# A change to a kernel

A Trainium2 kernel in raw Bass. Each change is traced through the code before it is run; then its result is given, and at the end why.

## The inputs

From the reference program:

~~~python
D_MODEL = 1024
BATCH = 1
SEQ = 256
DEPTH = 4
CTX_LEN = 256
GRID_W = 64
N_MIXERS = 3
EPS = 1e-6
NA_HEADS = 16
NA_HEAD_DIM = D_MODEL // NA_HEADS
NA_KH = 8
NA_KW = 16
NA_SCALE = NA_HEAD_DIM ** -0.5
RET_HEADS = 4
RET_QK_DIM = D_MODEL // RET_HEADS
RET_V_DIM = 2 * D_MODEL // RET_HEADS
RET_CHUNK = 128
ROPE_BASE = 10000.0
CONV_WIDTH = 31
FFN_HIDDEN = 2816
FFN_CONV_WIDTH = 3
N_NA_LAYERS = (DEPTH + 2) // 3
N_RET_LAYERS = (DEPTH + 1) // 3
N_CONV_LAYERS = DEPTH // 3
kernel_name = 'hybrid_na_retnet_conformer_dit'
F32 = jnp.float32
_drawn_inputs = setup_inputs
def setup_inputs(seed: int = 0) -> dict:
    key = jax.random.key(seed)
    ks = iter(jax.random.split(key, 48))
    D = D_MODEL
    def nrm(shape, scale):
        return jax.random.normal(next(ks), shape, F32) * scale
    base_logit = jnp.log(jnp.power(2.0, 5.0 + jnp.arange(RET_HEADS, dtype=F32)) - 1.0)
    return {
        'x': nrm((BATCH, SEQ, D), 1.0),
        'c': nrm((BATCH, D), 1.0),
        'ctx': nrm((BATCH, CTX_LEN, D), 1.0),
        'c_ctx': nrm((D,), 1.0),
        'ada_w': nrm((DEPTH, D, 6 * D), D ** -0.5),
        'ada_b': nrm((DEPTH, 6 * D), 0.02),
        'norm_mix': 1.0 + nrm((DEPTH, D), 0.1),
        'norm_ffn': 1.0 + nrm((DEPTH, D), 0.1),
        'na_w_qkv': nrm((N_NA_LAYERS, D, 3 * D), D ** -0.5),
        'na_w_o': nrm((N_NA_LAYERS, D, D), D ** -0.5),
        'na_q_gain': 1.0 + nrm((N_NA_LAYERS, NA_HEAD_DIM), 0.1),
        'na_k_gain': 1.0 + nrm((N_NA_LAYERS, NA_HEAD_DIM), 0.1),
        'na_rpb': nrm((N_NA_LAYERS, NA_HEADS, 2 * NA_KH - 1, 2 * NA_KW - 1), 0.1),
        'ret_w_q': nrm((N_RET_LAYERS, D, RET_HEADS * RET_QK_DIM), D ** -0.5),
        'ret_w_k': nrm((N_RET_LAYERS, D, RET_HEADS * RET_QK_DIM), D ** -0.5),
        'ret_w_v': nrm((N_RET_LAYERS, D, RET_HEADS * RET_V_DIM), D ** -0.5),
        'ret_w_g': nrm((N_RET_LAYERS, D, RET_HEADS * RET_V_DIM), D ** -0.5),
        'ret_w_o': nrm((N_RET_LAYERS, RET_HEADS * RET_V_DIM, D), (RET_HEADS * RET_V_DIM) ** -0.5),
        'ret_gn_gain': 1.0 + nrm((N_RET_LAYERS, RET_HEADS * RET_V_DIM), 0.1),
        'ret_decay_logit': base_logit + nrm((N_RET_LAYERS, 2, RET_HEADS), 0.1),
        'cv_w_pw1': nrm((N_CONV_LAYERS, D, 2 * D), D ** -0.5),
        'cv_b_pw1': nrm((N_CONV_LAYERS, 2 * D), 0.02),
        'cv_w_dw': nrm((N_CONV_LAYERS, CONV_WIDTH, D), CONV_WIDTH ** -0.5),
        'cv_b_dw': nrm((N_CONV_LAYERS, D), 0.02),
        'cv_ln_g': 1.0 + nrm((N_CONV_LAYERS, D), 0.1),
        'cv_ln_b': nrm((N_CONV_LAYERS, D), 0.02),
        'cv_w_pw2': nrm((N_CONV_LAYERS, D, D), D ** -0.5),
        'cv_b_pw2': nrm((N_CONV_LAYERS, D), 0.02),
        'ffn_w_up': nrm((DEPTH, D, 2 * FFN_HIDDEN), D ** -0.5),
        'ffn_w_dw': nrm((DEPTH, FFN_CONV_WIDTH, FFN_HIDDEN), FFN_CONV_WIDTH ** -0.5),
        'ffn_b_dw': nrm((DEPTH, FFN_HIDDEN), 0.02),
        'ffn_w_down': nrm((DEPTH, FFN_HIDDEN, D), FFN_HIDDEN ** -0.5),
    }
def setup_inputs(seed=0):
    import zlib
    import numpy as np
    out = dict(_drawn_inputs(seed))
    spreads = {}
    factors = {'na_q_gain': 4.091,
     'na_k_gain': 4.361,
     'na_rpb': 8.0,
     'cv_b_pw1': 8.0,
     'cv_b_dw': 8.0,
     'cv_ln_b': 8.0,
     'cv_b_pw2': 6.909,
     'ffn_b_dw': 3.375}
    for name, (base, spread) in spreads.items():
        noise = np.random.default_rng([zlib.crc32(name.encode()), seed]).standard_normal(out[name].shape)
        drawn = base * np.exp(spread * noise) if base else spread * noise
        out[name] = __import__('jax').numpy.asarray(drawn.astype(out[name].dtype))
    for name, factor in factors.items():
        out[name] = (out[name] * factor).astype(out[name].dtype)
    return out
~~~

## The kernel

This version passes the check below. Parts that the changes do not touch are left out, as marked.

~~~python
from contextlib import ExitStack
import numpy as np
import concourse.bass as bass
from concourse import mybir
F32 = mybir.dt.float32
F32R = mybir.dt.float32r
ALU = mybir.AluOpType
ACT = mybir.ActivationFunctionType
AX = mybir.AxisListType.X
P = 128
D = 1024
C = D // P
CTX = 256
SEQ = 256
T = CTX + SEQ
TB = T // P
# ... lines 17 to 20 left out
CT = slice(0, CTX)
XT = slice(CTX, T)
# ... lines 23 to 41 left out
FC = FFN_H // P
DOWN = (8, 8, 6)
SLOTS = 4
# ... lines 45 to 49 left out
FIRST_BANKS = (5, 6, 6, 4)
ADA_QK = 4
ADA_FIRST = ADA_START + ADA_QK
# ... lines 53 to 63 stand in the diff
FAR = 1e30
class Step:
    def __init__(self, first, per=0, i=0):
        self.first, self.per, self.i = first, per, i
        self.slot = first % SLOTS
        self.n = first + per * i
        self.lap = first // SLOTS + (per // SLOTS) * i
    def ahead(self, k):
        return Step(self.first + k, self.per, self.i)
def plan():
    group, tile, ready, cond = 0, 0, 0, 0
    layers = []
    for layer in range(DEPTH):
        p = {"mix": group, "mix_tile": tile, "mix_ready": ready}
        ready += 2 * C
        if layer % 3 == 0:
# ... lines 80 to 83 left out
            group, tile = p["o"] + 8, tile + 32
        elif layer % 3 == 1:
# ... lines 86 to 88 left out
            group, tile = p["o"] + 16, tile + 56
        else:
# ... lines 91 to 93 left out
            group, tile = p["o"] + 8, tile + 24
# ... lines 95 to 106 left out
        group, tile = p["down"] + C * len(DOWN), tile + 2 * FC + C
# ... lines 108 to 110 left out
class Heads:
    def __init__(self, layer):
        self.last = layer == DEPTH - 1
        self.blocks = (2, 3) if self.last else (0, 1, 2, 3)
        self.units = [(i, par, b) for i in range(C) for b in self.blocks for par in range(2)]
        self.n = len(self.units)
# ... lines 117 to 129 stand in the diff
        return sum(b < 2 for _, _, b in self.units[:n + 1])
def bodies(engine, count, unroll=False):
    if unroll:
        yield from range(count)
    else:
        with engine.Fori(0, count) as i:
            yield i
# ... lines 137 to 141 left out
def build(nc, x, ada, weights, ada_in, ada_bias, gain, na_gain, rpb, na_mask, rope, decay, dist, gn_gain,
# ... lines 143 to 145 left out
    with ctx:
        def sb(name, shape, dt=F32):
            return ctx.enter_context(nc.sbuf_tensor(name, shape, dt))
        def sem(name):
            return ctx.enter_context(nc.semaphore(name))
        X = sb("X", [P, C, T])
        Hhi = sb("Hhi", [P, C, T], F32R)
        Hlo = sb("Hlo", [P, C, T], F32R)
# ... lines 154 to 159 left out
        hb = sb("hb", [P, 2, T])
# ... lines 161 to 192 left out
        def region(*tensors):
            with ExitStack() as stack:
                return [stack.enter_context(nc.sbuf_tensor(n, s, dt)) for n, s, dt in tensors]
# ... lines 196 to 198 left out
        ada_raw, = region(("ada_raw", [P, 16, GROUP], F32))
        Ghi, Glo = region(("Ghi", [P, FC, T], F32R), ("Glo", [P, FC, T], F32R))
        _, first_squares = region(("first_skip", [P, 16 * GROUP], F32), ("first_squares", [P, C, T], F32))
        rows = hb[:, 0, :]
        cfull = hb[:, 1, 0:2 * C].rearrange("p (c s) -> p c s", s=2)
        _, ada_ring = region(("ada_skip", [P, MIXER], F32), ("ada_ring", [P, 4, GROUP], F32))
# ... lines 205 to 210 stand in the diff
        rel = rel_flat[:, CTX:].rearrange("p (h a k) -> p h a k", h=NA_HEADS, a=6)
        _, narrow_pT = region(
            ("narrow_skip", [P, 2 * C * T + TB * D + CTX + NA_HEADS * 6 * GRID_W + 2 * TB * CTX], F32),
            ("narrow_pT", [P, 2, 2, CTX], F32))
        _, rel_in = region(("na_qk", [P, 2 * C * T], F32), ("rel_in", [P, NA_HEADS // 2 * 6, GRID_W], F32))
        _, na_sq, na_root = region(("na_skip", [P, 2 * C * T + TB * D + CTX + NA_HEADS * 6 * GRID_W], F32),
# ... lines 217 to 230 left out
        U, Uhi, Ulo, odd, Wc, glu_s, Dhi, Dlo, w_hi, w_lo, one_d, pooled, products = region(
            ("U", [P, 2, 2, CTX + 2 * CONV_PAD], F32), ("Uhi", [P, 2, 2, CTX + 2 * CONV_PAD], F32R),
            ("Ulo", [P, 2, 2, CTX + 2 * CONV_PAD], F32R), ("odd", [P, 2, T], F32), ("Wc", [P, C, T], F32),
            ("glu_s", [P, 2, T], F32), ("Dhi", [P, 2, PE_TAPS, P], F32R), ("Dlo", [P, 2, PE_TAPS, P], F32R),
            ("w_hi", [P, C, PE_TAPS], F32R), ("w_lo", [P, C, PE_TAPS], F32R), ("one_d", [P, P], F32),
            ("pooled", [P, 2, T], F32), ("products", [P, PRODUCTS, T], F32))
        bank = [ctx.enter_context(nc.psum_tensor(f"bank{b}", [P, 512], F32)) for b in range(8)]
        first_ada = [sem(f"first_ada{s}") for s in range(16)]
# ... lines 239 to 244 stand in the diff
        cond_weighed = sem("cond_weighed")
        cond_scaled = sem("cond_scaled")
        cond_summed = sem("cond_summed")
# ... lines 248 to 253 left out
        lo_split = sem("lo_split")
        weights_used = sem("weights_used")
        tile_free = sem("tile_free")
# ... lines 257 to 279 left out
        h_hi = sem("h_hi")
        h_ready = sem("h_ready")
# ... lines 282 to 292 left out
        wide_copied = sem("wide_copied")
# ... lines 294 to 350 left out
        FREE0 = 4
# ... lines 352 to 396 left out
        def _(sp):
# ... lines 398 to 418 left out
            for layer, p in enumerate(layers):
# ... lines 420 to 423 left out
                done = SLOTS * (ADA_QK - 1) if layer == 0 else 0
# ... lines 425 to 432 left out
        def _(pool):
# ... lines 434 to 456 left out
            def pairs_staged(layer):
# ... lines 458 to 462 left out
                for half in range(2):
                    if half:
                        pool.wait_ge(rel_ready, 2 * j + 1)
                    for par in range(2):
                        for a in range(6):
                            at = (j * NA_HEADS + some * half) * RPB_H * RPB_W + (a + 5 - par) * RPB_W - 48
                            src = bass.AP(rpb.tensor, at, [[1, GRID_W], [RPB_H * RPB_W, some], [1, GRID_W]])
                            dst = rel_in[:, :, :].rearrange("p (h a) k -> p h a k", a=6)
# ... lines 471 to 502 left out
                    out_tile = p["mix_tile"] + 24
# ... lines 504 to 520 left out
                    out_tile = p["mix_tile"] + 48
# ... lines 522 to 542 left out
                    out_tile = p["mix_tile"] + 16
# ... lines 544 to 551 left out
        def _(pe):
            t = nc.tensor
            def idle_products(count, b=7):
                for n in range(count):
                    t.transpose(bank[b][:, 0:P], ident[:, :], ident[:, :])
# ... lines 557 to 560 left out
            def three_moving(dst, st, w, hi, lo, start, stop):
                t.matmul(dst, hi, Whi[:, st.slot, w], start=start, stop=False)
                t.matmul(dst, lo, Whi[:, st.slot, w], start=False, stop=False)
                return t.matmul(dst, hi, Wlo[:, st.slot, w], start=False, stop=stop)
            def tile(index, static, groups, hi, lo, tok, ready=None):
                pe.wait_ge(tile_free, index + 1)
                dst, k, count = bank[static % 4], 0, sum(n for _, n in groups)
                for st, n in groups:
                    pe.wait_ge(lo_split, st.n + 1)
                    for q in range(n):
                        if ready:
                            pe.wait_ge(ready[0], ready[1] + k + 1)
                        last = three(dst[:, tok], st, slice(P * q, P * q + P), hi[:, k, tok], lo[:, k, tok],
                                     k == 0, k == count - 1)
                        k += 1
                    last.then_inc(weights_used, 1)
# ... lines 577 to 614 left out
            def last_halves(index, tiles, groups, hi, lo, r):
                for m in tiles:
                    pe.wait_ge(tile_free, index + m + 1)
                    k, count = 0, sum(n for _, n in groups[m])
                    for st, n in groups[m]:
                        pe.wait_ge(lo_split, st.n + 1)
                        for q in range(n):
                            last = three(bank[m][:, CT], st, slice(P * q, P * q + P), hi[:, k, CT], lo[:, k, CT],
                                         k == 0, k == count - 1)
                            k += 1
                    last.then_inc(ctx_made, 1)
                done = 0
                for m in tiles:
                    k = 0
                    for st, n in groups[m]:
                        for q in range(n):
                            if done == 5:
                                norm_sum(r, CT)
                            if done == 10:
                                norm_spread(r, CT)
                            last = three(bank[9 - m][:, XT], st, slice(P * q, P * q + P), hi[:, k, XT],
                                         lo[:, k, XT], k == 0, k == count - 1)
                            k, done = k + 1, done + 1
                        last.then_inc(weights_used, 1)
# ... lines 639 to 652 left out
            def norm_sum(r, tok):
                pe.wait_ge(sum_step, sum_first(r + 1) - (2 if tok == CT and HALVED[r] == 2 else 0))
# ... lines 655 to 663 left out
            def first_norm_sum():
                for n, (done, c) in enumerate(((first_added, 3), (first_added_too, 7))):
                    pe.wait_ge(done, 3)
# ... lines 667 to 680 left out
            def first_tile(step, m, chunks):
                pe.wait_ge(lo_split, step.n + 1)
                for k in chunks:
                    pe.wait_ge(h_ready, 2 * k + 2)
                    last = three(bank[m][:, :], step, slice(P * k, P * k + P), Hhi[:, k, :], Hlo[:, k, :],
                                 k == 0, k == C - 1)
                    if k == C - 1:
                        last.then_inc(weights_used, 1)
            def first_tiles(p, steps):
                pe.wait_ge(tile_free, p["mix_tile"] + 4)
# ... lines 691 to 709 left out
            def tokens_major(first, count, tile0):
                for i, peeled_off in peeled(pe, count // 2):
                    for y in range(2):
                        for b in range(TB):
                            if not peeled_off:
                                pe.wait_ge(tile_free, tile0 + b + 1 + TB * (y - 1) + 2 * TB * i)
                            elif V_BANKS[y][b] < 4:
                                pe.wait_ge(tile_free, tile0 + V_BANKS[y][b] + 1)
                        for quarter in range(4):
                            st = Step(first + 4 * y + quarter, 8, i)
                            pe.wait_ge(lo_split, st.n + 1)
                            for q in range(2):
                                k = 2 * quarter + q
                                for b in range(TB):
                                    tk = slice(P * b, P * b + P)
# ... lines 725 to 730 stand in the diff
                qk0 = 2 * C * j
                def head_sum(k_static, k, tok):
                    pe.wait_ge(qk_squared, qk0 + k + 1)
                    t.matmul(bank[4 + k_static % 2][:, tok], one_head[:, :], na_sq[:, k_static % 2, tok],
                             start=True, stop=True).then_inc(qk_summed, 1)
                for nth, tok in ((0, ALL), (1, XT if last_layer else ALL)):
                    for i, first in ((0, True), (1, False)) if layer == 0 else peeled(pe, 2):
# ... lines 738 to 749 left out
                            three_tiles(p["mix_tile"], steps[:3], p["mix_ready"], 2 * layer)
# ... lines 751 to 753 left out
                                tile(p["mix_tile"] + k, m, [(steps[m], C)], Hhi, Hlo, tok)
# ... lines 755 to 757 left out
                                ada_slice(n)
                            if layer == 0 and n < ADA_QK and m == 3:
                                ada_cols(ADA_START + n)
# ... lines 761 to 768 stand in the diff
                    half = slice(64 * par, 64 * par + 64)
                    if n >= 4:
                        pe.wait_ge(exped, h.u0 + n - 3)
# ... lines 772 to 778 left out
                def turn(n):
                    i, par, b = h.units[n]
# ... lines 781 to 789 left out
                    last.then_inc(p_turned, 1)
                def attend(n):
                    i, stream = h.ends[n]
                    copies(n - 1)
# ... lines 794 to 829 stand in the diff
                        three_tiles(p["mix_tile"], [Step(p["mix"] + m) for m in range(3)], p["mix_ready"], 2)
                    for m in range(3 if first else 0, 4):
                        tile(p["mix_tile"] + m + 4 * i, m, [(Step(p["mix"] + m, 4, i), C)], Hhi, Hlo, ALL)
                tokens_major(p["v"], 4, p["mix_tile"] + 16)
                pe.wait_ge(rope_step, 17)
                def scores(h):
                    for kb in range(TB):
                        if h and kb < 3:
                            pe.wait_ge(weighted, 3 * (h - 1) + kb + 1)
                        elif h == 0 and kb in (0, 2):
                            pe.wait_ge(tile_free, FREE0 + p["mix_tile"] + (28 if kb == 0 else 29))
                        dst = bank[kb][:, :] if kb < 2 else bank[2][:, CTX * (kb - 2):CTX * (kb - 1)]
# ... lines 842 to 846 left out
                def mix_values(h):
                    for kb in range(TB):
                        pe.wait_ge(score_lo, 3 * h + min(kb, 2) + 1)
                        for b in range(0 if kb < 2 else 2, TB):
                            if h and kb == 0:
                                pe.wait_ge(gn_done, TB * (h - 1) + b + 1)
                            if h == 0 and kb == 0 and b == 0:
                                pe.wait_ge(tile_free, FREE0 + p["mix_tile"] + 32)
# ... lines 855 to 870 left out
                            tile(p["mix_tile"] + 32 + m, m, [(Step(p["g"] + m), C)], Hhi, Hlo, ALL)
                    mix_values(h)
                tile(p["mix_tile"] + 34, 2, [(Step(p["g"] + 2), C)], Hhi, Hlo, ALL)
# ... lines 874 to 882 left out
                        tile(p["mix_tile"] + 32 + m + 4 * i, m, [(Step(p["g"] + m, 4, i), C)], Hhi, Hlo, ALL)
                groups = [[(Step(p["o"] + 2 * m), 8), (Step(p["o"] + 2 * m + 1), 8)] for m in range(C)]
                for m in range(C - 1):
                    tile(p["mix_tile"] + 48 + m, m, groups[m], Yhi, Ylo, ALL,
                         (tile_free, FREE0 + p["mix_tile"] + 32) if m == 0 else None)
                last_halves(p["mix_tile"] + 52, (3,), groups[4:], Yhi, Ylo, 3)
            def conv(p):
# ... lines 890 to 892 left out
                        three_tiles(p["mix_tile"], steps + [steps[1].ahead(1)], p["mix_ready"], 4)
                    else:
                        for m in range(1 if c == 1 else 0, 2):
                            tile(p["mix_tile"] + 2 * c + m, 2 * c + m, [(steps[m], C)], Hhi, Hlo, ALL)
                def taps_of(c):
# ... lines 898 to 902 left out
                    for n, tap in enumerate(pe_taps):
                        window = slice(tap, tap + CTX)
                        hi, lo = Uhi[:, k, :, window], Ulo[:, k, :, window]
                        dst = bank[6 + k][:, :].rearrange("p (s n) -> p s n", s=2)
# ... lines 907 to 947 left out
                groups = [[(Step(p["o"] + m), C)] for m in range(C)]
                for i, first in ((0, True), (1, False)):
                    if first:
                        two_tiles(p["mix_tile"] + 16, [Step(p["o"] + m) for m in range(2)], ALL, p["o_ready"])
                    for m in range(2 if first else 0, 4 if first else 2):
                        tile(p["mix_tile"] + 16 + m + 4 * i, m, groups[m if first else 4 + m], Hhi, Hlo, ALL)
                last_halves(p["mix_tile"] + 20, (2, 3), groups[4:], Hhi, Hlo, 5)
            def ffn(layer, p):
# ... lines 956 to 972 left out
                groups = [[(Step(p["down"] + 3 * m + q), DOWN[q]) for q in range(3)] for m in range(C)]
# ... lines 974 to 1004 left out
        def _(act):
            a = nc.scalar
            def split_group(st):
                act.wait_ge(raw_loaded[st.slot], 16 * (st.lap + 1))
                a.activation(Whi[:, st.slot, :], raw[:, st.slot, :], ACT.Copy).then_inc(hi_split, 1)
            def split(st):
                st = st.ahead(LEAD)
                if not isinstance(st.n, int) or st.n < n_groups:
                    split_group(st)
            def load_weights(n, per=0, i=0):
                act.dma_start(cond_w[:, n % COND_SLOTS, :], ada[4 * ADA_FIRST + n + per * i, :, :])\
                    .then_inc(cond_loaded[n % COND_SLOTS], 16)
            def sum_products(n, per=0, i=0):
                nth = shared_before(n)
                act.wait_ge(cond_scaled, nth + 1 + per * i)
                w = cond_w[:, n % COND_SLOTS, :]
                a.activation(w, w, ACT.Copy, accum_out=cond_sum[:, n % COND_SLOTS, 0:1]).then_inc(cond_summed, 1)
            def reload(n, end, per=0, i=0):
                if n + COND_SLOTS < end:
                    if shared(n):
                        act.wait_ge(cond_summed, shared_before(n) + 1 + per * i)
                    else:
                        act.wait_ge(cond_weighed, weighed(n) + per * i)
                    load_weights(n + COND_SLOTS, per, i)
            def square_last(r, tok):
                if tok == CT:
                    act.wait_ge(ctx_added, ctx_first(r + 1))
                else:
                    act.wait_ge(tile_free, FREE0 + residual_end(r))
# ... lines 1034 to 1039 left out
            def high(r, half, first, end):
                k0 = 2 * C * r + (C * half if r < 2 * DEPTH - 1 else 0)
                hs = XT if half else CT
# ... lines 1043 to 1065 left out
            def na(layer, p):
                j = layer // 3
                last_layer = layer == DEPTH - 1
                qk0 = 2 * C * j
                def root_of(k_static, k, tok):
# ... lines 1071 to 1081 stand in the diff
                    for i in bodies(act, 2, layer == 0):
                        for m in range(4):
                            k = 8 * nth + m + 4 * i
                            st = Step(p["mix"] + 8 * nth + m, 4, i)
                            act.wait_ge(weights_used, st.n + 1)
# ... lines 1087 to 1091 left out
                        root_of(3, 8 * nth + 3 + 4 * i, tok)
                if layer == 0:
                    act.wait_ge(ada_used, ADA_QK)
# ... lines 1095 to 1115 stand in the diff
                    act.wait_ge(p_turned, h.u0 + n + 1)
                    before = n // 4 - (4 if last_layer else 2)
                    if before >= 0:
                        act.wait_ge(attended, h.u0 // 4 + before + 1)
                    a.activation(wide_pT[:, h.parity(i), par, :, P * (b - 2):P * (b - 1)],
                                 bank[4 + n % 2][:, :].rearrange("p (k q) -> p k q", q=P), ACT.Copy)\
                        .then_inc(wide_copied, 1)
                def exponentials(n):
                    i, par, b = h.units[n]
# ... lines 1125 to 1127 left out
                        act.wait_ge(p_turned, h.u0 + n - 5)
                    a.activation(prob[n % 6][:, keys], bank[n % 4][:, keys], ACT.Exp, bias=peak[:, n % 4:n % 4 + 1],
                                 scale=1.0 if b < 2 else -1.0, accum_out=psum_p[:, n // 2 % 4, par:par + 1]).then_inc(exped, 1)
# ... lines 1131 to 1139 stand in the diff
                        if 0 <= n - 6 < h.n and h.units[n - 6][2] >= 2:
# ... lines 1141 to 1151 stand in the diff
                    if layer == 0 and m:
                        for n in in_out(m - 1):
                            reload(n, p["cond_end"])
            def retention(p):
                act.wait_ge(weights_used, p["mix"])
# ... lines 1157 to 1165 left out
                for i in bodies(act, 2):
                    for y in range(2):
                        for quarter in range(4):
                            split(Step(p["v"] + 4 * y + quarter, 8, i))
                        act.wait_ge(weights_used, Step(p["v"] + 4 * y + 3, 8, i).n + 1)
# ... lines 1171 to 1179 left out
                def high_scores(h):
                    act.wait_ge(ret_scored, 3 * h + 3)
                    for b in range(3):
                        act.wait_ge(weighted, 3 * h + b + 1)
                        a.activation(Ahi[h][b], A[h % 2][b], ACT.Copy).then_inc(score_hi, 1)
# ... lines 1185 to 1197 left out
                for c in range(RET_VC):
                    act.wait_ge(gn_turned, c + 1)
                    a.activation(OT[:, c, :], bank[4 + c % 4][:, :], ACT.Copy).then_inc(ot_copied, 1)
                a.preload_act_table(ACT.Silu)
                for i, first in peeled(act, 4):
                    for m in range(4):
                        st = Step(p["g"] + m, 4, i)
                        act.wait_ge(weights_used, st.n + 1)
# ... lines 1206 to 1209 left out
                        a.activation(Yhi[:, m + 4 * i, :], ring[m], ACT.Copy).then_inc(y_hi, 1)
# ... lines 1211 to 1235 left out
                    act.wait_ge(tile_free, FREE0 + p["mix_tile"] + 2 * c + 1)
# ... lines 1237 to 1349 left out
        def _(dve):
# ... lines 1351 to 1355 left out
            def split(st):
                st = st.ahead(LEAD)
                if not isinstance(st.n, int) or st.n < n_groups:
                    split_group(st)
            mod_slices = mod[:, :, :, :].rearrange("p l c s -> p (l c) s")
            bias_slices = bias_ada[:, :, :].rearrange("p l c -> p (l c)")
            def weigh(n, scratch, per=0, i=0, follows=True):
                slot = n % COND_SLOTS
                dve.wait_ge(cond_loaded[slot], 16 * (n // COND_SLOTS + 1) + 16 * (per // COND_SLOTS) * i)
                if follows:
                    cond_store(n - COND_SLOTS, per, i)
                    dve.wait_ge(mod_ready, 4 * ADA_FIRST + n - COND_SLOTS + 1 + per * i)
                w = cond_w[:, slot, :]
                first = weighed(n - 1) if n else 0
                for q, r in enumerate((1,) if shared(n) else (0, 1)):
                    if first + q:
                        dve.wait_ge(cond_weighed, first + q + per * i)
                    last = v.scalar_tensor_tensor(scratch, w, 1.0, cond[:, r, :],
                                                  ALU.mult, ALU.mult, accum_out=cond_sum[:, slot, r:r + 1])
                    last.then_inc(cond_weighed, 1)
# ... lines 1376 to 1417 left out
            def normed_chunks(r, half, first, end):
                layer, part = r // 2, r % 2
                hs = XT if half else CT
# ... lines 1421 to 1446 left out
            def first_scale(half, done):
                at = slice(4 * half, 4 * half + 4)
                dve.wait_ge(mod_ready, 8 * (half + 1))
                v.scalar_tensor_tensor(scale[:, 0, at, :], mod[:, 0, C + 4 * half:C + 4 * half + 4, :], 1.0,
                                       gains[:, 0, 0, at].unsqueeze(2).to_broadcast([P, 4, 2]),
                                       ALU.add, ALU.mult).then_inc(done, 1)
                dve.wait_ge(done, 1)
            def first_chunks(first, end, splits):
                def low(n):
                    c, half = divmod(n, 2)
                    hs = XT if half else CT
                    dve.wait_ge(h_hi, n + 1)
                    v.scalar_tensor_tensor(Hlo[:, c, hs], ring[n % 4][:, hs], mod[:, 0, c, half:half + 1],
                                           Hhi[:, c, hs].bitcast(F32), ALU.add, ALU.subtract).then_inc(h_ready, 1)
                for c in range(first, end):
                    for half, hs in halves(ALL):
                        n = 2 * c + half
                        if n >= 4:
                            dve.wait_ge(h_ready, n - 3)
                        v.scalar_tensor_tensor(ring[n % 4][:, hs], X[:, c, hs], scale[:, 0, c, half:half + 1],
                                               spread_bank(0, ALL)[:, hs], ALU.mult, ALU.mult).then_inc(norm_scaled, 1)
# ... lines 1468 to 1472 left out
            def norm_halves(r, tiles, add_half, following):
# ... lines 1474 to 1480 left out
                if len(tiles) == 2:
                    dve.wait_ge(weights_used, following[0].n + 1)
# ... lines 1483 to 1486 left out
                dve.wait_ge(weights_used, following[1].n + 1)
# ... lines 1488 to 1493 left out
            def add_half(layer, part):
                def add(m, src, half, hs, done):
                    v.scalar_tensor_tensor(X[:, m, hs], src[:, hs], mod[:, layer % 2, C * (3 * part + 2) + m, half:half + 1],
                                           X[:, m, hs], ALU.mult, ALU.add).then_inc(done, 1)
                return add
            def residual(layer, part, src, m, tok):
# ... lines 1500 to 1502 left out
                last.then_inc(tile_free, 1)
            def projected(layer, part, first, stride, tok, hosted, end=0):
# ... lines 1505 to 1507 left out
                for m in range(whole):
# ... lines 1509 to 1513 left out
                    dve.wait_ge(weights_used, st.ahead(stride - 1).n + 1)
                    residual(layer, part, bank[m % 4], m, tok)
                    split(st.ahead(stride - 1))
                    for n in hosted(stride * m + stride - 1):
                        weigh(n, hb[:, :, :].rearrange("p k t -> p (k t)"))
                if end:
                    cond_flush(end)
                if whole < C:
                    for q in range(stride * (C - whole) - 2):
# ... lines 1523 to 1545 stand in the diff
                qk0 = 2 * C * j
                for nth, tok in ((0, ALL), (1, XT if last_layer else ALL)):
                    part = 1 - nth
                    def normed(m, k, i, tok):
# ... lines 1550 to 1552 left out
                        v.scalar_tensor_tensor(QK[:, C * part + m + 4 * i, tok], bank[m][:, tok],
                                               qk_gain[:, j, part:part + 1],
                                               na_root[:, m, tok], ALU.mult, ALU.mult).then_inc(tile_free, 1)
                    for i in bodies(dve, 2, layer == 0):
                        n = 2 * nth + i if layer == 0 else ADA_QK
                        for m in range(4):
# ... lines 1559 to 1563 left out
                            if m:
                                normed(m - 1, k - 1, i, tok)
                            if layer or k:
# ... lines 1567 to 1575 stand in the diff
                    keys = CT if b < 2 else ALL
                    dve.wait_ge(scored, h.u0 + n + 1)
                    if b >= 2:
                        at = CTX + (2 * i + par) * 6 * GRID_W + (2 * GRID_W if b == 2 else 0)
                        bias = bass.AP(rel_flat[:, :].tensor, rel_flat[:, :].offset,
# ... lines 1581 to 1592 left out
                def scale_wide(s):
                    if h.units[2 * s][2] >= 2:
                        dve.wait_ge(inverted, h.u0 // 2 + s + 1)
                        for par in range(2):
                            p = prob[(2 * s + par) % 6]
                            v.tensor_scalar(p, p, rinv[:, s % 4, par:par + 1], None, ALU.mult).then_inc(wide_scaled, 1)
                def copy_turned(n):
                    i, par, b = h.units[n]
# ... lines 1601 to 1603 left out
                    v.tensor_copy(narrow_pT[:, par, :, P * b:P * b + P],
                                  bank[4 + n % 2][:, CT].rearrange("p (k q) -> p k q", q=P)).then_inc(narrow_copied, 1)
                def out_low(n):
# ... lines 1607 to 1613 stand in the diff
                    if 2 * s < h.n:
                        peaks(2 * s)
# ... lines 1616 to 1620 left out
                        if 0 <= n < h.n and h.units[n][2] < 2:
                            copy_turned(n)
                    if 0 < s <= h.n // 2:
# ... lines 1624 to 1633 stand in the diff
            def retention(p):
                cos, sin = cos_sin[:, 0, :], cos_sin[:, 1, :]
                dve.wait_ge(cos_loaded, 32)
# ... lines 1637 to 1644 left out
                for i in bodies(dve, 4):
                    for k in range(2):
                        split(Step(p["mix"] + 2 * k, 4, i))
                        st = Step(p["mix"] + 2 * k + 1, 4, i)
                        dve.wait_ge(weights_used, st.n + 1)
# ... lines 1650 to 1654 left out
                        v.tensor_copy(QKr[:, j, CT], first[:, CT]).then_inc(tile_free, 1)
                        v.tensor_tensor(rope_t[:, 2, :], second[:, XT], sin, ALU.mult)
                        v.tensor_tensor(rope_t[:, 3, :], second[:, XT], cos, ALU.mult)
                        v.tensor_copy(QKr[:, j + 1, CT], second[:, CT]).then_inc(tile_free, 1)
                        dve.wait_ge(tile_free, FREE0 + p["mix_tile"] + 2 * k + 2 + 4 * i)
# ... lines 1660 to 1664 left out
                for i in bodies(dve, 2):
                    for y in range(2):
                        for quarter in range(4):
                            split(Step(p["v"] + 4 * y + quarter, 8, i))
                        for b in range(TB):
                            dve.wait_ge(ret_v_hi, TB * y + b + 1 + 2 * TB * i)
                            at = bass.ts(2 * i + y, 512)
                            v.tensor_tensor(Vlo[:, b, at], bank[V_BANKS[y][b]][:, :], Vhi[:, b, at].bitcast(F32),
                                            ALU.subtract).then_inc(tile_free, 1)
# ... lines 1674 to 1715 left out
            def conv(p):
# ... lines 1717 to 1732 left out
                for c in range(C):
# ... lines 1734 to 1741 left out
                    dve.wait_ge(tile_free, FREE0 + p["mix_tile"] + 2 * c + 1)
                    dve.sem_inc(tile_free, 1)
                    done = (len(taps) + 1) * c
# ... lines 1745 to 1793 left out
                    dve.wait_ge(tile_free, FREE0 + p["mix_tile"] + 16 + c - 1)
# ... lines 1795 to 1805 left out
                        dve.wait_ge(tile_free, FREE0 + p["mix_tile"] + 16 + c - 1)
# ... lines 1807 to 1891 left out
    for layer in range(DEPTH):
# ... lines 1893 to 1967 left out
~~~

## The check

Each version is built for the chip and then run in the instruction-level simulator with its race detector on. The run must end, and the outputs must be finite and agree with the reference within bounds. A version can fail by a data race, a semaphore race, a deadlock, NaN or inf, wrong values, a read of memory that it has not written, or a refusal by the build. The simulator fills memory that was never written with NaN and refuses most reads of bytes that still belong to an earlier tile.

## Change 1, to the kernel above

~~~diff
--- before.py
+++ after.py
@@ -53,11 +53,10 @@
 QUAD = P // 4
 COND_SLOTS = 3
 PER_LAP = 3
-IN_V = 8
-V_LATE = 2
-LATE_SPLITS = (5, 9)
+IN_V = 4
+OUT_SPLITS = ((17, 19, 21), (13, 14, 15))
 IN_HEADS = 0
-IN_O = ()
+IN_O = (0, 1, 3, 4)
 IN_DOWN = ((0, 0, 1, 1) + tuple(range(2, 21)), tuple(g for g in range(20) if g % 4 != 3))
 HALVED = (0, 2, 1, 1, 1, 2, 1, 0)
 V_BANKS = (6, 7, 0, 1), (2, 3, 4, 5)
@@ -117,13 +116,22 @@
         self.u0 = 8 * C if self.last else 0
         self.wide0 = 4 * C if self.last else 0
         per = 2 * len(self.blocks)
+        self.fill = (3, 3, 2) * TB if self.last else (3, 3, 2) + (2,) * 12
+        self.filled = [sum(self.fill[:s]) for s in range(len(self.fill) + 1)]
+        self.splits = OUT_SPLITS[self.last]
         self.ends = {n: (n // per, 0 if n % 8 == 3 and not self.last else 1) for n in range(3, self.n, 4)}
     def group(self, n):
         return n // 4
     def parity(self, i):
         return i % 2 if self.last else 0
-    def out_bank(self, i, stream):
-        return 6 + (i % 2 if self.last else stream)
+    def out_half(self, i, stream):
+        half = i % 2 if self.last else stream
+        return slice(CTX * half, CTX * (half + 1))
+    def items(self, s):
+        return range(self.filled[s], self.filled[s + 1]) if s < len(self.fill) else range(0)
+    def block_after(self, s):
+        done = self.filled[s] if 0 < s < len(self.filled) else 0
+        return done // C - 1 if done and done % C == 0 else None
     def wide(self, n):
         return self.wide0 + sum(b >= 2 for _, _, b in self.units[:n + 1])
     def narrow(self, n):
@@ -205,6 +213,8 @@
         _, cond_w = region(("cond_skip", [P, 2 * FC * T], F32), ("cond_w", [P, COND_SLOTS, GROUP], F32))
         _, cond = region(("cond_in_skip", [P, RETENTION], F32), ("cond", [P, 2, D], F32))
         _, cos_sin = region(("cos_skip", [P, 2 * C * T + 2 * TB * D], F32), ("cos_sin", [P, 2, SEQ], F32))
+        Out, = region(("Out", [P, 2 * C, T], F32R))
+        Ohi, Olo = Out[:, 0:C, :], Out[:, C:2 * C, :]
         QK, V, rel_flat, wide_pT = region(
             ("QK", [P, 2 * C, T], F32), ("V", [P, TB, D], F32), ("rel", [P, CTX + NA_HEADS * 6 * GRID_W], F32),
             ("wide_pT", [P, 2, 2, TB, CTX], F32))
@@ -239,6 +249,7 @@
         ada_loaded = [sem(f"ada_loaded{s}") for s in range(4)]
         ada_used = sem("ada_used")
         v_made = sem("v_made")
+        v_block = sem("v_block")
         cond_spread = sem("cond_spread")
         cond_ready = sem("cond_ready")
         cond_loaded = [sem(f"cond_loaded{s}") for s in range(COND_SLOTS)]
@@ -725,6 +736,20 @@
                                     last = three_moving(bank[V_BANKS[y][b]][:, :], st, slice(512 * q, 512 * q + 512),
                                                         Hhi[:, k, tk], Hlo[:, k, tk], k == 0, k == C - 1)
                             last.then_inc(weights_used, 1)
+            def values_early(first, tile0):
+                for b in range(TB):
+                    if V_BANKS[0][b] < 4:
+                        pe.wait_ge(tile_free, tile0 + V_BANKS[0][b] + 1)
+                for quarter in range(4):
+                    st = Step(first + quarter)
+                    pe.wait_ge(lo_split, st.n + 1)
+                    for q in range(2):
+                        k = 2 * quarter + q
+                        for b in range(TB):
+                            tk = slice(P * b, P * b + P)
+                            last = three_moving(bank[V_BANKS[0][b]][:, :], st, slice(512 * q, 512 * q + 512),
+                                                Hhi[:, k, tk], Hlo[:, k, tk], k == 0, k == C - 1)
+                    last.then_inc(weights_used, 1)
             def na(layer, p):
                 j = layer // 3
                 last_layer = layer == DEPTH - 1
@@ -761,8 +786,23 @@
                         head_sum(3, 8 * nth + 3 + 4 * i, tok)
                 if layer == 0:
                     pe.wait_ge(mod_ready, 4 * ADA_FIRST)
-                tokens_major(p["v"], 2, p["mix_tile"] + 16)
+                values_early(p["v"], p["mix_tile"] + 16)
                 h = Heads(layer)
+                v0 = (TB + 2) * j
+                def late_values(n):
+                    b, k = divmod(n, C)
+                    st = Step(p["v"] + 4 + k // 2)
+                    if b == 0:
+                        pe.wait_ge(lo_split, st.n + 1)
+                    elif k == 0:
+                        pe.wait_ge(v_made, v0 + 2 + b)
+                    tk = slice(P * b, P * b + P)
+                    last = three_moving(bank[7][:, :], st, slice(512 * (k % 2), 512 * (k % 2) + 512),
+                                        Hhi[:, k, tk], Hlo[:, k, tk], k == 0, k == C - 1)
+                    if k == C - 1:
+                        last.then_inc(v_block, 1)
+                    if b == TB - 1 and k % 2:
+                        t.nop().then_inc(weights_used, 1)
                 def scores(n):
                     i, par, b = h.units[n]
                     keys = CT if b < 2 else ALL
@@ -794,36 +834,39 @@
                     copies(n)
                     if h.group(n) >= 2:
                         pe.wait_ge(h_ready, p["o_ready"] + h.group(n) - 1)
+                    if i >= C // 2:
+                        pe.wait_ge(v_made, v0 + 2 + TB)
                     turned = wide_pT[:, h.parity(i), :, :, :] if stream else narrow_pT
                     n_keys = TB if stream else 2
                     for kb in range(n_keys):
                         for par in range(2):
-                            last = t.matmul(bank[h.out_bank(i, stream)][64 * par:64 * par + 64, 0:CTX],
+                            last = t.matmul(bank[6][64 * par:64 * par + 64, h.out_half(i, stream)],
                                             V[:, kb, NA_HD * (2 * i + par):NA_HD * (2 * i + par + 1)],
                                             turned[:, par, kb, :], start=kb == 0, stop=kb == n_keys - 1)
                     last.then_inc(attended, 1)
                 for s in range(h.n // 2 + 4):
                     if s == 0:
                         pe.wait_ge(tile_free, FREE0 + p["mix_tile"] + 2 * C + TB)
-                    if s == 1:
-                        pe.wait_ge(tile_free, FREE0 + p["mix_tile"] + 2 * C + 2 * TB)
                     for n in (2 * s, 2 * s + 1):
                         if n < h.n:
                             scores(n)
-                    if s < 4:
-                        idle_products(16 if s == 3 else 5)
+                    items = h.items(s)
+                    for n in items[:1]:
+                        late_values(n)
                     for n in (2 * s - 6, 2 * s - 5):
                         if 0 <= n < h.n:
                             turn(n)
+                    for n in items[1:]:
+                        late_values(n)
                     if 2 * s - 7 in h.ends:
                         attend(2 * s - 7)
                 tok = XT if last_layer else ALL
                 pe.wait_ge(h_ready, p["o_ready"] + (C if last_layer else 2 * C))
                 groups = [[(Step(p["o"] + m), C)] for m in range(C)]
                 for m in range(C if last_layer else C - 2):
-                    tile(p["mix_tile"] + 24 + m, m, groups[m], Hhi, Hlo, tok)
+                    tile(p["mix_tile"] + 24 + m, m, groups[m], Ohi, Olo, tok)
                 if not last_layer:
-                    last_halves(p["mix_tile"] + 28, (2, 3), groups[4:], Hhi, Hlo, 1)
+                    last_halves(p["mix_tile"] + 28, (2, 3), groups[4:], Ohi, Olo, 1)
             def retention(p):
                 for i, first in peeled(pe, 4):
                     if first:
@@ -1071,11 +1114,13 @@
                     act.wait_ge(qk_summed, qk0 + k + 1)
                     a.activation(na_root[:, k_static % 4, tok], bank[4 + k_static % 2][:, tok], ACT.Sqrt,
                                  bias=eps[:, :], scale=1.0 / NA_HD).then_inc(qk_root, 1)
-                def evict_v(y):
-                    act.wait_ge(weights_used, p["v"] + 4 * y + 4)
+                def evict_early():
+                    act.wait_ge(weights_used, p["v"] + 4)
                     for b in range(2, TB):
-                        a.activation(V[:, b, 512 * y:512 * (y + 1)], bank[V_BANKS[y][b]][:, :], ACT.Copy)\
-                            .then_inc(v_made, 1)
+                        a.activation(V[:, b, 0:512], bank[V_BANKS[0][b]][:, :], ACT.Copy).then_inc(v_made, 1)
+                def evict_late(b):
+                    act.wait_ge(v_block, TB * j + b + 1)
+                    a.activation(V[:, b, 512:1024], bank[7][:, :], ACT.Copy).then_inc(v_made, 1)
                 if layer:
                     a.preload_act_table(ACT.Sqrt)
                 for nth, tok in ((0, ALL), (1, XT if last_layer else ALL)):
@@ -1095,21 +1140,16 @@
                     for n in range(COND_SLOTS):
                         load_weights(n)
                 a.preload_act_table(ACT.Exp)
-                late = V_LATE if layer == 0 else 0
-                for q in range(8 - late):
+                for q in range(4):
                     split(Step(p["v"] + q))
-                    if layer == 0 and q == 5:
-                        evict_v(0)
                     if layer == 0 and q:
                         sum_products(q - 1)
                         reload(q - 1, p["cond_end"])
-                    if layer and q in (5, 7):
-                        evict_v(q // 2 - 2)
-                if late:
-                    sum_products(7 - late)
-                    reload(7 - late, p["cond_end"])
+                evict_early()
+                split(Step(p["v"] + 4))
                 if layer == 0:
-                    evict_v(1)
+                    sum_products(3)
+                    reload(3, p["cond_end"])
                 h = Heads(layer)
                 def copy_turned(n):
                     i, par, b = h.units[n]
@@ -1131,9 +1171,11 @@
                 def out_high(n):
                     i, stream = h.ends[n]
                     act.wait_ge(attended, h.u0 // 4 + n // 4 + 1)
-                    a.activation(Hhi[:, i, XT if stream else CT], bank[h.out_bank(i, stream)][:, 0:CTX], ACT.Copy)\
+                    a.activation(Ohi[:, i, XT if stream else CT], bank[6][:, h.out_half(i, stream)], ACT.Copy)\
                         .then_inc(h_hi, 1)
                 for s in range(h.n // 2 + 5):
+                    if h.block_after(s) is not None:
+                        evict_late(h.block_after(s))
                     for n in (2 * s, 2 * s + 1):
                         if n < h.n:
                             exponentials(n)
@@ -1141,11 +1183,8 @@
                             copy_turned(n - 6)
                     if 2 * s - 9 in h.ends:
                         out_high(2 * s - 9)
-                    if s < late:
-                        sum_products(8 - late + s)
-                        reload(8 - late + s, p["cond_end"])
-                    if s in LATE_SPLITS[:late]:
-                        split(Step(p["v"] + 8 - late + LATE_SPLITS.index(s)))
+                    if s in h.splits:
+                        split(Step(p["v"] + 5 + h.splits.index(s)))
                 a.preload_act_table(ACT.Sqrt)
                 for m in range(C if last_layer else C - 2):
                     split(Step(p["o"] + m))
@@ -1523,23 +1562,17 @@
                         split(Step(first + stride * whole + q))
                     norm_halves(r, tuple(range(whole, C)), add_half(layer, part),
                                 [Step(first + stride * C - 2 + n) for n in range(2)])
-            def tokens_major(first, count, dst, hosts=False, late=0, shared_from=None):
-                for i in bodies(dve, count // 2):
-                    for y in range(2):
-                        for quarter in range(4 - late * y):
-                            split(Step(first + 4 * y + quarter, 8, i))
-                            if hosts:
-                                weigh(4 * y + quarter, hb[:, :, :].rearrange("p k t -> p (k t)"),
-                                      follows=4 * y + quarter >= COND_SLOTS)
-                        if y and late:
-                            weigh(8 - late, hb[:, :, :].rearrange("p k t -> p (k t)"))
-                        dve.wait_ge(weights_used, Step(first + 4 * y + 3, 8, i).n + 1)
-                        for b in range(TB if shared_from is None else 2):
-                            v.tensor_copy(dst[:, b, bass.ts(2 * i + y, 512)], bank[V_BANKS[y][b]][:, :])\
-                                .then_inc(tile_free, 1)
-                        if shared_from is not None:
-                            dve.wait_ge(v_made, shared_from + 2 * y + 2)
-                            dve.sem_inc(tile_free, 2)
+            def values_early(first, hosts, made):
+                for quarter in range(4):
+                    split(Step(first + quarter))
+                    if hosts:
+                        weigh(quarter, hb[:, :, :].rearrange("p k t -> p (k t)"), follows=quarter >= COND_SLOTS)
+                dve.wait_ge(weights_used, first + 4)
+                for b in range(2):
+                    v.tensor_copy(V[:, b, 0:512], bank[V_BANKS[0][b]][:, :]).then_inc(tile_free, 1)
+                dve.wait_ge(v_made, made + 2)
+                dve.sem_inc(tile_free, 2)
+                split(Step(first + 4))
             def na(layer, p):
                 j = layer // 3
                 last_layer = layer == DEPTH - 1
@@ -1567,9 +1600,9 @@
                                 split(Step(p["mix"] + 8 * nth + m, 4, i))
                         normed(3, 8 * nth + 3 + 4 * i, i, tok)
                 dve.wait_ge(rel_ready, 2 * j + 2)
-                late = V_LATE if layer == 0 else 0
                 v.memset(rel_flat[:, 0:CTX], 0.0).then_inc(biased, 1)
-                tokens_major(p["v"], 2, V, layer == 0, late, 4 * j)
+                v0 = (TB + 2) * j
+                values_early(p["v"], layer == 0, v0)
                 h = Heads(layer)
                 def peaks(n):
                     i, par, b = h.units[n]
@@ -1607,7 +1640,7 @@
                     i, stream = h.ends[n]
                     hs = XT if stream else CT
                     dve.wait_ge(h_hi, p["o_ready"] + n // 4 + 1)
-                    v.tensor_tensor(Hlo[:, i, hs], bank[h.out_bank(i, stream)][:, 0:CTX], Hhi[:, i, hs].bitcast(F32),
+                    v.tensor_tensor(Olo[:, i, hs], bank[6][:, h.out_half(i, stream)], Ohi[:, i, hs].bitcast(F32),
                                     ALU.subtract).then_inc(h_ready, 1)
                 dve.wait_ge(biased, j + 1)
                 for s in range(h.n // 2 + 5):
@@ -1624,10 +1657,10 @@
                         scale_wide(s - 1)
                     if 2 * s - 9 in h.ends:
                         out_low(2 * s - 9)
-                    if s < late - 1:
-                        weigh(9 - late + s, narrow_pT[:, :, :, :].rearrange("p a b c -> p (a b c)"))
-                    if s - 1 in LATE_SPLITS[:late]:
-                        split(Step(p["v"] + 8 - late + LATE_SPLITS.index(s - 1)))
+                    if s - 1 in h.splits:
+                        split(Step(p["v"] + 5 + h.splits.index(s - 1)))
+                dve.wait_ge(v_made, v0 + 2 + TB)
+                dve.sem_inc(tile_free, TB)
                 tok = XT if last_layer else ALL
                 projected(layer, 0, p["o"], 1, tok, in_out if layer == 0 else lambda m: (),
                           0 if layer else IN_V + IN_HEADS + len(IN_O))
~~~

### Trace

1. Hunks in order.
   - Constants: `IN_V` 4, `OUT_SPLITS`, `IN_O` (0, 1, 3, 4).
   - `Heads`: `fill`, `filled`, `items`, `block_after`; `out_bank` (6 or 7) becomes `out_half`, a column half.
   - Region: `Out` (F32R), with views `Ohi` and `Olo`.
   - Semaphore: `v_block`.
   - PE: `values_early` (banks 6, 7, 0, 1), `late_values` (bank 7), `attend` in bank 6 halves, changed loop, o tiles read `Ohi`/`Olo`.
   - ACT: `evict_early`, `evict_late`, `out_high`, splits.
   - DVE: `values_early`, `out_low`, splits, final `sem_inc(tile_free, TB)`.

2. Do the fill tables close? Layer 0: (3,3,2) plus twelve 2s gives 32 items over 15 trips; `filled` reaches 8, 16, 24, 32 at s = 3, 7, 11, 15. The last layer reaches them at 3, 6, 9, 12. `block_after` returns 0, 1, 2, 3 there, and index 15 lies inside the 16 entries. The 32 items are 4 blocks × 8 chunks, so every value tile is completed.

3. Can bank 7 be overwritten or hang? Item 0 runs after `pe.wait_ge(tile_free, ... 2 * C + TB)`, which covers DVE's early copy from bank 7. Item 8 (b=1, k=0, trip 3) waits `v_made >= v0+3`: two early evictions plus block 0. ACT runs `evict_late(0)` first in trip 3 and needs `v_block` 1, raised by item 7 in PE trip 2. Item 16 waits v0+4, raised in ACT trip 7 in layer 0 and trip 6 in the last. No cycle appears. Each layer adds 2+4 to `v_made`, matching `(TB + 2) * j`, and `v_block` advances by `TB` per j.

4. Is the late half of V ready when read? `V[:, b, 512:1024]` is first used at i=4. The added `if i >= C // 2` waits `v0 + 2 + TB`, meaning all six evictions. In layer 0 that attend is n=35, s=21, after trip 15; in the last layer n=19, s=13, after trip 12. This closes.

5. Weight slots. `late_values` uses v+4 to v+7. `weights_used` for v+4 comes from item 25, at PE trip 11 in layer 0 or 9 in the last; the others follow within three trips. The value of `LEAD` is left out. If it were 3, `split(Step(v+4))` before the loop would prepare v+7 in v+3's slot, already used, and the splits at 17, 19 and 21 (13, 14, 15 in the last layer) would come after the uses. The increment is `t.nop().then_inc(weights_used, 1)`. The Trainium skill's PSUM page warns that a nop's increment is no completion signal. The later splits lie several trips behind those matmuls, and ACT has meanwhile waited on attended and turned results issued after them, so the printed ACT splits are ordered anyway. DVE's corresponding splits at s-1 also trail later score traffic. No failure is shown here.

6. Does `Out` overwrite live QK? Both start the region: `Ohi[:, i]` covers QK row i and `Olo[:, i]` row C+i. In layer 0, pair 0 ends stream 0 at n=3, yet units 4 to 7 still need its keys. Their scores are issued in PE trips 2 and 3; `attend(3)` is in trip 5. PE matmuls complete in order, so `attended` implies those scores finished, and `out_high` waits for it. Other pairs shift by the same distance. The last layer ends a pair at its fourth unit, whose scores also precede. `Hhi` stays readable for late values. This closes.

7. `tile_free`: the old code raised 8 for V; the new code raises 4 early and 4 after the loop. PE's s=0 wait needs only the first 4, and the o tiles get the full total. The cond counts are 4 in V plus 4 in o, with `sum_products(3)` closing the V part. These agree.

8. Accumulation flags in bank 6: `start=kb == 0` clears whole-bank bits in the written quadrants. Each attend finishes one half before the next attend starts the other, and par 0 and par 1 use quadrants 0-1 and 2-3. Data in the other half stays. Values are safe.

9. Is bank 6 safe between engines? The old `out_bank` alternated 6 and 7, so PE wrote one bank while group g-1 was read from the other. Now every group is in bank 6. The unchanged guard is `if h.group(n) >= 2: pe.wait_ge(h_ready, p["o_ready"] + h.group(n) - 1)`. For g=2 it waits o_ready+1: only group 0's `out_low` is done. Group 1 has no required completion.

10. Could another wait supply that order? For g=2, n=11, PE attends in trip 9. ACT's `out_high` for group 1 (n=7) is trip 8: 2·8-9=7. The call `copies(11)` needs unit 11's copy, which ACT makes in trip 8 (2·8+1-6=11), in the loop placed before `out_high`; for narrow units DVE copies, also before `out_low`. Scores 18 and 19 in PE trip 9 need `exped` for 14 and 15, made in ACT trip 7. Items 20 and 21 carry no `v_made` wait, as 16 did. Turns 12 and 13 have waits partly left out, but their probabilities come from ACT trip 6 and scaling from DVE trip 7. None reaches `out_high(7)` or `out_low(7)`.

11. A later trip: g=9, n=39, PE trip 23. The guard gives group 7; group 8's reads sit in trip 22, after the copy of unit 39. The `v_made` wait is long satisfied. In the last layer `out_half` alternates by i%2 in the same bank. At g=1, item 16 orders ACT's trip 6 through `evict_late(1)`, but not DVE's `out_low(3)`.

12. So PE may write one half of bank 6 while ACT or DVE reads the other, in the same bank and quadrants. The Trainium skill's PSUM page says that disjoint columns of one bank × quadrant still collide, and to guard by bank rather than address.

13. Weighing: counts, V readiness, QK reuse and has_written close. The open fault is bank 6, which recurs in nearly every group. It is a missing order rather than certain overlap, since the reads usually come early. The forecast is a PSUM bank conflict reported as a data race; the doubt is whether the checked timing brings the two together.

Verdict before the run: it fails with a data race (chance of passing: 35 in 100).

### Result

The version failed with a data race.

~~~text
PsumBankConflict: PSUM bank conflict (core 0): PE WRITE(bank6) and the earlier DVE READ(bank6) both use PSUM bank 6, partitions 0-31, and nothing orders them: the earlier instruction is DVE instruction #163 and engine PE is only synchronized with DVE instructions through #161.
Prior Instruction I-14023 : DVE TensorTensor wait:S[h_hi]>=17 out=[dt.float32r@Out_set+4096:[[8192, 128], [1, 256]]] in=[dt.float32@bank6_set:[[512, 128], [1, 256]], dt.float32@Out_set:[[8192, 128], [1, 256]]] op=AluOpType.subtract  update:S[h_ready]++1
Current Instruction I-2389 :  PE Matmult wait:S[wide_copied]>=4 out=[dt.float32@bank6_set+256:[[512, 64], [1, 256]]] in=[dt.float32@wide_pT_set:[[4096, 128], [1, 256]], dt.float32@V_set:[[4096, 128], [1, 64]]] start_tensor_calc=True stop_tensor_calc=False tile_size=(128, 64) tile_position=(0, 0) 
~~~

## Trying a fix

Step 9 found this fault. `h_hi` 17 and Out+4096 name group 0's `out_low`; `wide_copied` 4 and bank6+256 name group 1's `attend`, which `if h.group(n) >= 2` exempts altogether. Every group after the first must wait for its predecessor's read, which also separates the next ACT read.

~~~diff
--- before.py
+++ after.py
@@ -833,6 +833,6 @@
                     copies(n - 1)
                     copies(n)
-                    if h.group(n) >= 2:
-                        pe.wait_ge(h_ready, p["o_ready"] + h.group(n) - 1)
+                    if h.group(n) >= 1:
+                        pe.wait_ge(h_ready, p["o_ready"] + h.group(n))
                     if i >= C // 2:
                         pe.wait_ge(v_made, v0 + 2 + TB)
~~~

With the new count, `attend` of group g waits for `out_low` of groups 0 to g-1, each of which follows its `out_high`. The awaited `out_low` stands one DVE trip earlier and needs an `attend` two PE trips earlier, so no cycle appears in the printed order. The remaining doubt is a second fault that the early stop hid: slot reuse, the weighing counts or the overlay `Out`, parts of which rest on left-out lines. Chance of passing: 80 in 100.

The patched version failed with a data race.

~~~text
RaceCondition: Single-core race (core 0)
WRITE(raw) without proper synchronization with prior op READ(Wlo) which is PE instruction #822, but this WRITE is only synchronized with PE instructions through #817. The current op is SDMA packets on HWDGE queue of SP (qSPDynamicHW) engines 0,1,2,3,4,5,6,7,8,9,10,11,12,13,14,15 (#59 on engine 0).
Prior Instruction I-2474 :  PE Matmult out=[dt.float32@bank7_set:[[512, 128], [1, 512]]] in=[dt.float32r@Wlo_set:[[4096, 128], [1, 512]], dt.float32r@Hhi_set+384:[[4096, 128], [1, 128]]] start_tensor_calc=False stop_tensor_calc=False tile_size=(128, 128) tile_position=(0, 0) 
[cut]
~~~

### A second try, on top of the first

The bank 6 message is gone; another fault that it hid now shows. I-2474 reads Wlo at offset 0 with Hhi+384: slot 0, k=0, b=3, the last matmul of item 24 in `late_values`. Item 25 ends weight step v+4, but its release is `t.nop().then_inc(weights_used, 1)`, set by the change. Step 5 noted that a nop proves no completion, yet followed only the splits. The writer is an SP DMA into raw, ordered with PE through #817, short of #822; raw and Wlo likely share storage, and SP likely waits on `weights_used` (left out; the message is cut). The matmul must carry the increment. Item 31 would then carry two, so it gives `weights_used`, and `evict_late(3)` waits for that; `v_block` keeps TB - 1 increments per layer.

~~~diff
--- before.py
+++ after.py
@@ -800,8 +800,8 @@
                     last = three_moving(bank[7][:, :], st, slice(512 * (k % 2), 512 * (k % 2) + 512),
                                         Hhi[:, k, tk], Hlo[:, k, tk], k == 0, k == C - 1)
-                    if k == C - 1:
+                    if k == C - 1 and b < TB - 1:
                         last.then_inc(v_block, 1)
                     if b == TB - 1 and k % 2:
-                        t.nop().then_inc(weights_used, 1)
+                        last.then_inc(weights_used, 1)
                 def scores(n):
                     i, par, b = h.units[n]
@@ -1120,5 +1120,8 @@
                         a.activation(V[:, b, 0:512], bank[V_BANKS[0][b]][:, :], ACT.Copy).then_inc(v_made, 1)
                 def evict_late(b):
-                    act.wait_ge(v_block, TB * j + b + 1)
+                    if b < TB - 1:
+                        act.wait_ge(v_block, (TB - 1) * j + b + 1)
+                    else:
+                        act.wait_ge(weights_used, p["v"] + 8)
                     a.activation(V[:, b, 512:1024], bank[7][:, :], ACT.Copy).then_inc(v_made, 1)
                 if layer:
~~~

Items 25, 27, 29 and 31 now release v+4 to v+7 on completion, so a load that waits for its slot follows every read of it. Item 31 raises `weights_used` to v+8, exactly what `evict_late(3)` awaits; items 7, 15 and 23 give `v_block` three increments per layer, matching the new base. No wait moves to another trip. A third hidden fault in the weighing or in the later layers remains possible. Chance of passing: 77 in 100.

The patched version passed the check.

The pass bears out both causes. The patch cures both faults: the first edit orders each bank 6 write after the preceding group's reads, giving up their overlap, and the second moves the weight release onto the matmul. That SP waits on `weights_used` was guessed from left-out lines; the pass supports it, since only the release of that semaphore was moved for those weight steps. "The matmul must carry the increment" is too strong: an increment on a drain instruction, which waits for the engine to go idle, also serves. The patched version was not run on a chip.

## Why change 1 failed

Two rules of the Trainium skill's PSUM page decide the case. The first is to guard PSUM by bank and quadrant, since disjoint columns still collide. Before the change, `out_bank` alternated banks 6 and 7, so a wait for the group two back was enough.

The second is that a nop's increment signals no completion, because the sequencer waits only for earlier instructions to be dispatched. Before the change, `tokens_major` put `last.then_inc(weights_used, 1)` on the matmul itself.

On a chip the first fault does harm whenever the two accesses overlap, with `PSUM_COLLISION` and wrong read data. The second can let a reload overwrite weights that a matmul still reads. Neither overlap was run.

The trace in hindsight. The forecast was right, and step 9 decided it; it began at group 2, while the reported pair is group 0's `out_low` and group 1's `attend` in layer 0. Step 5's "No failure is shown here" was wrong: it named the nop's rule but followed only the ACT and DVE splits, and the second run reported an SP DMA into `raw`. Step 13's "The open fault is bank 6" was therefore one fault short. Step 10, "unit 11's copy, which ACT makes in trip 8", is false: unit 11 has b=1, so it is narrow and DVE copies it. Step 11, "item 16 orders ACT's trip 6", is false for the last layer: `evict_late(1)` stands at the top of ACT trip 6, before `out_high(3)`, so only ACT trip 5 is covered. Step 5 also rested on an unseen `LEAD`, and step 10 on turn waits left out. The first run settled step 13's doubt whether the check shows the conflict: the message says that nothing orders the two accesses.

To carry over. When outputs that alternated between two PSUM banks are packed into column halves of one, recount the reuse wait: where the groups share a quadrant, it or another wait must cover every other engine's reads of the immediately preceding group, from group 1 on. When a release is moved to a nop, check every engine that waits on it, DMA issuers included: a nop with no covering wait or drain before it does not show that the matmuls before it have finished.
